# Two-layer model with three mixing branches and a gated feed-forward network

A Trainium2 kernel in Tile, and a series of changes to it. Each change is traced through the code, then its result is given.

`Weights` loads weight pieces by DMA on the sync queue. The scalar and vector engines split each one into `whi` and `wlo` tiles of six slots per tag, and `W.get` hands out these units strictly in the order of `srcs`. Each layer mixes through three branches that go by way of DRAM scratch, merges them under gates, and adds the result to the residual `x`. In the feed-forward part `pair_products` forms seven half-size products in PSUM banks, `up` applies a three-tap filter and the `AF.Silu` gate, and the down products add a group of two or three activations at a time into `x`. Tile generates all semaphores, so an access waits for the accesses it depends on, and a tile gets its slot at its first write once an earlier tile has released it.

## The inputs

The reference program's inputs, by name, type and shape:

~~~text
x_prompt: float32 [1, 512, 1024]
x_sample: float32 [1, 256, 1024]
norm_mix: float32 [2, 1024]
w_in: float32 [2, 1024, 7696]
gate_bias: float32 [2, 3072]
ssd_conv_w: float32 [2, 5, 1024]
ssd_conv_b: float32 [2, 1024]
ssd_dt_bias: float32 [2, 2, 8]
ssd_a_log: float32 [2, 2, 8]
ssd_d: float32 [2, 8]
ssd_norm: float32 [2, 512]
ret_theta: float32 [2, 2, 4]
na_rpb: float32 [2, 8, 15, 31]
w_branch: float32 [2, 3, 512, 1024]
w_out: float32 [2, 1024, 1024]
norm_ffn: float32 [2, 1024]
ffn_w_up: float32 [2, 1024, 5632]
ffn_conv_w: float32 [2, 3, 5632]
ffn_conv_b: float32 [2, 5632]
ffn_w_down: float32 [2, 2816, 1024]
norm_final: float32 [1024]
~~~

## The kernel

This version passes the check below. Parts that the changes do not touch are left out, as marked.

~~~python
import numpy as np
import concourse.bass as bass
import concourse.tile as tile
from concourse import mybir
F32 = mybir.dt.float32
F32R = mybir.dt.float32r
I32 = mybir.dt.int32
AF = mybir.ActivationFunctionType
OP = mybir.AluOpType
P = 128
D = 1024
NK = D // P
DEPTH = 2
TP = 512
TS = 256
T = TP + TS
NT = T // P
FF = 2816
NFF = FF // P
EPS = 1e-6
NEG = -1e30
ROWS_P = 8
GW = 64
XBC_TILES = (4, 5, 6, 7, 0, 1, 2, 3)
C_Z, C_XBC, C_DT, C_RQ, C_RV, C_RG = 0, 512, 1536, 1552, 2064, 2576
C_NQ, C_NK, C_NV, C_GATE = 3088, 3600, 4112, 4624
O_CW, O_CB, O_GB, O_DTB, O_AL, O_SD, O_TH, O_THP, O_FW, O_FB, O_SN = (
    0, 40, 48, 72, 88, 104, 112, 120, 124, 256, 300)
NPAR = 812
DOWN_GROUPS = tuple(tuple(range(a, b)) for a, b in zip((0, 3, 6, 9, 12, 15, 18, 20), (3, 6, 9, 12, 15, 18, 20, 22)))
TH = T // 2
def _fpiece(w, c0):
    return w[:, c0:c0 + P].reshape(NK, P, P).transpose(1, 0, 2).reshape(P, D)
def _pair(w, c0, c1):
    a, b = _fpiece(w, c0), _fpiece(w, c1)
    yield np.concatenate([a[:, :512], b[:, 512:]], 1)
    yield np.concatenate([b[:, :512], a[:, 512:]], 1)
def _tpieces(w, c0):
    for j in range(NK // 2):
        yield w[j * 2 * P:(j + 1) * 2 * P, c0:c0 + 512].reshape(2, P, 512).transpose(1, 0, 2).reshape(P, D)
def _na_bias(rpb):
    cols = np.arange(GW)
    start = np.clip(cols - 8, 0, GW - 16)
    L, H = rpb.shape[:2]
    padded = np.concatenate([rpb.reshape(L, H, -1), np.full((L, H, 1), NEG, rpb.dtype)], -1)
    none = padded.shape[-1] - 1
    out = np.full((6, P, 256), none, np.int64)
    for u in range(6):
        if u < 4:
            q = [(r, 16 * u + c) for r in range(8) for c in range(16)]
            blocks = [(0, 8), (8, 24), (24, 40), (40, 56), (56, 64)][u:u + 2]
            k = [(r, c) for a, b in blocks for r in range(8) for c in range(a, b)]
        else:
            q = [(r, c) for r in range(2 * (u - 4), 2 * (u - 4) + 2) for c in range(GW)]
            k = [(r, c) for r in range(4) for c in range(GW)]
# ... lines 56 to 59 left out
        ok = (k[None, :, 1] >= s) & (k[None, :, 1] < s + 16)
        out[u, :, :len(k)] = np.where(ok, dr * 31 + np.clip(dc, 0, 30), none)
    b = padded[:, :, out]
    b = b.reshape(L, 4, 2, 6, P, 256).transpose(0, 3, 1, 4, 2, 5)
    return np.ascontiguousarray(b.reshape(L, 6, 4, P, 512))
def _params(i):
    L = DEPTH
    out = np.zeros((L, P, NPAR), np.float32)
    def feat(a, n):
        return a.reshape(n, P, -1).transpose(1, 0, 2).reshape(P, -1)
    for l in range(L):
        o = out[l]
# ... lines 72 to 84 left out
        o[:, O_SN:O_SN + 512] = i["ssd_norm"][l][None]
    return out
def layout(i):
    i = {k: np.asarray(v) for k, v in i.items()}
    wp, wz = [], []
    for l in range(DEPTH):
        w = i["w_in"][l]
        dz = np.concatenate([w[:, C_DT:C_DT + 16], w[:, C_Z:C_Z + 512]], 1)
        for s in range(2):
            for j in range(2):
                wz.append(dz[j * 512:(j + 1) * 512, s * 264:(s + 1) * 264]
                          .reshape(4, P, 264).transpose(1, 0, 2).reshape(P, 1056))
        for t in XBC_TILES:
            wp.append(_fpiece(w, C_XBC + t * P))
        for c in (C_RQ, C_RV, C_RG):
            wp.extend(_tpieces(w, c))
        for t in range(8):
            wp.append(_fpiece(w, C_NQ + t * P))
        wp.extend(_tpieces(w, C_NV))
        for t in range(24):
            wp.append(_fpiece(w, C_GATE + t * P))
        for b in range(3):
            wb = i["w_branch"][l, b]
            for m in range(0, 8, 2):
                wp.append(wb[:, m * P:(m + 2) * P].reshape(4, P, 2, P).transpose(1, 2, 0, 3).reshape(P, D))
        for h in range(2):
            wp.extend(_tpieces(i["w_out"][l], h * 512))
        wu, wd = i["ffn_w_up"][l], i["ffn_w_down"][l]
        for g in DOWN_GROUPS:
            for f in g:
                wp.extend(_pair(wu, f * P, FF + f * P))
            for f in g:
                wp.append(wd[f * P:(f + 1) * P])
    norms = []
    for l in range(DEPTH):
        norms += [i["norm_mix"][l], i["norm_ffn"][l]]
    norms.append(i["norm_final"])
    half = 32
    inv = np.float32(1.0) / (10000.0 ** (np.arange(half) / half)).astype(np.float32)
    ang = (np.arange(TP, dtype=np.float32)[:, None] * inv[None, :]).astype(np.float32)
    cs = np.stack([np.cos(ang), np.sin(ang)], 1).astype(np.float32)
    cs = cs.reshape(4, P, 64).transpose(1, 0, 2).reshape(P, 256)
    return {
        "x": np.concatenate([i["x_prompt"].reshape(TP, D), i["x_sample"].reshape(TS, D)], 0),
        "wp": np.stack(wp),
        "wz": np.stack(wz),
        "par": _params(i),
        "norms": np.ascontiguousarray(np.broadcast_to(np.stack(norms)[:, None], (2 * DEPTH + 1, P, D))),
        "nab": _na_bias(i["na_rpb"]),
        "rot": np.ascontiguousarray(cs),
    }
class Weights:
    SLOTS = 6
    def __init__(self, tc, pool, srcs, ahead_dma=3, ahead=2):
        self.nc, self.pool = tc.nc, pool
        self.srcs = srcs
        self.units = [(j, u) for j, s in enumerate(srcs) for u in range(4 if len(s) == 2 else 1)]
        self.raw, self.ready = {}, []
        self.nd = self.ns = self.ng = self.nf = 0
        self.ad, self.ahead = ahead_dma, ahead
    def _dma(self):
        item = []
        for src, n in self.srcs[self.nd]:
            r = self.pool.tile([P, 1056], F32, name="wraw", tag="wraw", bufs=2)
            self.nc.sync.dma_start(r[:, :n], src)
            item.append(r[:, :n])
        self.raw[self.nd] = item
        self.nd += 1
    def _parts(self, r):
        n = r.shape[-1]
        hi = self.pool.tile([P, 1056], F32R, name="whi", tag="whi", bufs=self.SLOTS)
        lo = self.pool.tile([P, 1056], F32R, name="wlo", tag="wlo", bufs=self.SLOTS)
        self.nc.scalar.activation(hi[:, :n], r, AF.Copy)
        self.nc.vector.tensor_tensor(lo[:, :n], r, hi[:, :n].bitcast(F32), op=OP.subtract)
        self.ready.append((hi, lo))
        self.ns += 1
    def _split(self):
        j, u = self.units[self.ns]
        while self.nd <= j:
            self._dma()
        item = self.raw[j]
        h0, h1 = slice(0, 512), slice(512, 1024)
        add = lambda o, x, y: self.nc.vector.tensor_tensor(o, x, y, op=OP.add)
        r = item[0]
        if len(item) == 2:
            q = item[1]
            if u == 1:
                r = q[:, h1]
            elif u == 2:
                add(r[:, h1], r[:, h1], q[:, h0])
                add(q[:, h0], q[:, h0], r[:, h0])
                add(r[:, h0], r[:, h0], r[:, h1])
            elif u == 3:
                r = q
                add(q[:, h1], q[:, h1], item[0][:, h0])
        self._parts(r)
        while self.nd < min(len(self.srcs), j + 1 + self.ad):
            self._dma()
    def fill(self, ahead=None):
        n = min(len(self.units), self.nf + self.SLOTS, self.ng + (ahead or self.ahead))
        while self.ns < n:
            self._split()
    def get(self, n=1):
        self.nf = self.ng
        self.ng += n
        while self.ns < self.ng:
            self._split()
        self.fill()
        return [self.ready.pop(0) for _ in range(n)]
    def free(self, n=1):
        self.nf += n
        self.fill(self.SLOTS)
class Side:
    def __init__(self):
        self.q = []
        self.acc = 0.0
    def add(self, gen):
        self.q.append(gen)
    def _one(self):
        while self.q:
            try:
                next(self.q[0])
                return True
            except StopIteration:
                self.q.pop(0)
        return False
    def pump(self, n):
        self.acc += n
        while self.acc >= 1.0:
            self.acc -= 1.0
            if not self._one():
                self.acc = 0.0
    def drain(self):
        while self._one():
            pass
def body(tc, nc, a, depth=DEPTH, dbg=None):
    from contextlib import ExitStack
    ctx = ExitStack()
    cst = ctx.enter_context(tc.tile_pool(name="cst", bufs=1))
    wpool = ctx.enter_context(tc.tile_pool(name="wts", bufs=1))
    base = ctx.enter_context(tc.tile_pool(name="base", bufs=1))
    dram = ctx.enter_context(tc.tile_pool(name="dram", bufs=1, space=bass.MemoryType.DRAM))
    psum = ctx.enter_context(tc.tile_pool(name="psum", bufs=8, space=bass.MemoryType.PSUM))
    mm, tr = nc.tensor.matmul, nc.tensor.transpose
    act, tt, stt, ts = (nc.scalar.activation, nc.vector.tensor_tensor,
                        nc.vector.scalar_tensor_tensor, nc.vector.tensor_scalar)
    BANKS = {"acc": 4, "mx": 3, "po": 1}
    def mxbank(name="mx", tag="mx"):
        return psum.tile([P, 512], F32, name=name, tag=tag, bufs=BANKS[tag])
    ictx = ExitStack()
    ip = ictx.enter_context(tc.tile_pool(name="ints", bufs=1))
    jp = ip.tile([P, P], I32, name="jp")
    nc.gpsimd.iota(jp, pattern=[[1, P]], base=0, channel_multiplier=-1)
    masks = {}
    for n, op in (("ident", OP.is_equal), ("U", OP.is_ge), ("Y", OP.is_le)):
        m = cst.tile([P, P], F32, name="mask" + n)
# ... lines 241 to 244 left out
    for n, op in (("V", OP.is_lt), ("W", OP.is_gt)):
        m = cst.tile([P, P], F32R, name="maskr" + n)
# ... lines 247 to 249 left out
    ones = cst.tile([P, P], F32, name="ones")
    nc.vector.memset(ones, 1.0)
    coli = cst.tile([P, 1], I32, name="coli")
    nc.gpsimd.iota(coli, pattern=[[0, 1]], base=0, channel_multiplier=1)
    col = cst.tile([P, 2], F32, name="col")
    ts(col[:, 0:1], coli, -1.0, float(P - 1), op0=OP.mult, op1=OP.add)
    ts(col[:, 1:2], coli, 0.0, None, op0=OP.add)
    ictx.close()
    nhalf = cst.tile([P, 8], F32, name="nhalf")
    nc.vector.memset(nhalf, -0.5)
    rot = cst.tile([P, 4, 2, 32], F32, name="rot")
    hT = [cst.tile([P, NK, T], F32R, name="hTh"), cst.tile([P, NK, T], F32R, name="hTl")]
    srcs = []
    np_ = nz_ = 0
    per = a["wp"].shape[0] // DEPTH
    for l in range(depth):
        for _ in range(4):
            srcs.append([(a["wz"][nz_], 1056)])
            nz_ += 1
        n = per - 3 * NFF
        srcs += [[(a["wp"][np_ + j], D)] for j in range(n)]
        np_ += n
        for g in DOWN_GROUPS:
            for _ in g:
                srcs.append([(a["wp"][np_ + j], D) for j in range(2)])
                np_ += 2
            for _ in g:
                srcs.append([(a["wp"][np_], D)])
                np_ += 1
    W = Weights(tc, wpool, srcs)
    side = Side()
    def f_mm(acc, wh, wl, nk, r, parts=((0, TP), (TP, TS))):
        for c0, n in parts:
            for k in range(nk):
                o = acc[c0][:, :n]
                rh, rl = r[0][:, k, c0:c0 + n], r[1][:, k, c0:c0 + n]
                mm(o, wh[:, k, :], rh, start=(k == 0), stop=False)
                mm(o, wh[:, k, :], rl, start=False, stop=False)
                mm(o, wl[:, k, :], rh, start=False, stop=(k == nk - 1))
    def acc_tile():
        return {0: mxbank("acc", "acc"), TP: mxbank("acc", "acc")}
    RANGES = ((0, TP), (TP, TS))
    def f_job():
        (wh, wl), = W.get()
        v = lambda w: w[:, :D].rearrange("p (k c) -> p k c", c=P)
        acc = acc_tile()
        f_mm(acc, v(wh), v(wl), NK, hT)
        return acc
    def t_mm(o, t, ws, n, kper):
        ts_ = slice(t * P, (t + 1) * P)
        for k in range(NK):
            wh, wl = ws[k // kper]
            cs = slice((k % kper) * n, (k % kper) * n + n)
            mm(o, hT[0][:, k, ts_], wh[:, cs], start=(k == 0), stop=False)
            mm(o, hT[0][:, k, ts_], wl[:, cs], start=False, stop=False)
            mm(o, hT[1][:, k, ts_], wh[:, cs], start=False, stop=(k == NK - 1))
    def t_job(n, kper, evac, pump):
        ws = W.get(NK // kper)
        for t in range(NT):
            ps = mxbank("acc", "acc")
            t_mm(ps[:, :n], t, ws, n, kper)
            side.pump(pump)
            evac(t, ps)
    def split_to(dst, k0, k1, cols, ps, scale=None, eng=None):
        hi, lo = dst[0][:, k0:k1, cols], dst[1][:, k0:k1, cols]
        act(hi, ps, AF.Copy, scale=1.0 if scale is None else scale)
        if scale is None:
            tt(lo, ps, hi.bitcast(F32), op=OP.subtract)
        else:
            stt(lo, ps, scale, hi.bitcast(F32), op0=OP.mult, op1=OP.subtract)
    def st4(name):
        return base.tile([P, 1024], F32, name=name, tag="st4", bufs=2)
    def small(shape, name, bufs=4):
        return base.tile(shape, F32, name=name, tag="sm_" + name, bufs=bufs)
    def rstd_of(out, ssq, n, eps):
        w = out.shape[-1]
        nc.gpsimd.tensor_scalar(out, ssq, 1.0 / n, eps, op0=OP.mult, op1=OP.add)
        nc.gpsimd.tensor_tensor(out, out, nhalf[:, :w], op=OP.pow)
    def norm_rows(dst, x, gb):
        ssq = small([P, 1], "ssq")
        act(dst, x, AF.Square, accum_out=ssq)
        rs = small([P, 1], "rs")
        rstd_of(rs, ssq, D, EPS)
        stt(dst, x, rs, gb, op0=OP.mult, op1=OP.mult)
    def norm_to_hT(t, x, gb):
        xn = st4("xn")
        norm_rows(xn, x, gb)
        return lambda: transpose_hT(t, xn)
    def transpose_hT(t, xn):
        for half in range(2):
            ps = mxbank("tp")
            p3 = ps.rearrange("p (k c) -> p k c", c=P)
            for k in range(4):
                tr(p3[:, k, :], xn[:, (half * 4 + k) * P:(half * 4 + k + 1) * P], ident)
            split_to(hT, half * 4, half * 4 + 4, slice(t * P, (t + 1) * P), p3)
    def load_gb(i):
        gb = base.tile([P, D], F32, name="gb", tag="gb", bufs=1)
        nc.sync.dma_start(gb, a["norms"][i])
        return gb
    x_scr = dram.tile([T, D], F32, name="x_scr")
    def bc(ap, shape):
        return ap.to_broadcast(shape)
    def layer(l, x_in, prev_x):
        last = l == depth - 1
        par = base.tile([P, NPAR], F32, name="par", tag="par", bufs=1)
        mctx = ExitStack()
# ... lines 356 to 358 left out
        m = mctx.enter_context(tc.tile_pool(name=f"mix{l}", bufs=1))
        def mt(shape, name, tag, bufs, dt=F32):
            return m.tile(shape, dt, name=name, tag=tag, bufs=bufs)
        cwh = mt([P, 48], "cwh", "cwh", 1)
        ea = mt([P, 16], "ea", "ea", 1)
        gbh = base.tile([P, 24], F32, name="gbh", tag="gbh", bufs=1)
        def load_par():
            nc.sync.dma_start(par, a["par"][l])
            if l == 0:
                nc.sync.dma_start(rot.rearrange("p a b c -> p (a b c)"), a["rot"])
            ts(cwh, par[:, O_CW:O_CW + 48], 0.5, None, op0=OP.mult)
            ts(gbh, par[:, O_GB:O_GB + 24], 0.5, None, op0=OP.mult)
            act(ea, par[:, O_AL:O_AL + 16], AF.Exp)
        z_scr = dram.tile([T, 512], F32, name=f"z_scr{l}")
        xbc_scr = dram.tile([8, P, 772], F32, name=f"xbc_scr{l}")
        qk_scr = dram.tile([T, 512], F32, name=f"qk_scr{l}")
        rv_scr = dram.tile([T, 512], F32, name=f"rv_scr{l}")
        rg_scr = dram.tile([T, 512], F32, name=f"rg_scr{l}")
        nv_scr = dram.tile([T, 512], F32, name=f"nv_scr{l}")
        nqk_scr = dram.tile([8, P, T], F32, name=f"nqk_scr{l}")
        gate_scr = dram.tile([24, P, T], F32, name=f"gate_scr{l}")
        o_scr = [dram.tile([T, 512], F32, name=f"o_scr{l}_{b}") for b in range(3)]
        def silu2(dst, src):
            act(dst, src, AF.Tanh, scale=0.5)
            stt(dst, dst, 1.0, src, op0=OP.add, op1=OP.mult)
        def rows(scr, t):
            return scr[t * P:(t + 1) * P]
        dts = mt([P, NT, 16], "dts", "dts", 1)
        dtb = par[:, O_DTB:O_DTB + 16]
        def z_evac0(t, ps):
            tt(dts[:, t, :], ps[:, :16], dtb, op=OP.add)
            s = mt([P, 264], "zst", "cv", 4)
            silu2(s[:, :248], ps[:, 16:264])
            nc.sync.dma_start(rows(z_scr, t)[:, :248], s[:, :248])
        def z_evac1(t, ps):
            s = mt([P, 264], "zst", "cv", 4)
            silu2(s, ps[:, :264])
            nc.sync.dma_start(rows(z_scr, t)[:, 248:], s)
        xts = []
        if l == 0:
            for t in range(2):
                xts.append(mt([P, D], "xt", "ld4", 2))
                nc.sync.dma_start(xts[t], x_in[t * P:(t + 1) * P])
            gb = load_gb(0)
        zw = W.get(4)
        load_par()
        for tp in range(NT // 2):
            if l == 0:
                for t in (2 * tp, 2 * tp + 1):
# ... lines 408 to 411 left out
            for s_, ev in ((0, z_evac0), (1, z_evac1)):
                for t in (2 * tp, 2 * tp + 1):
                    ps = mxbank("acc", "acc")
                    t_mm(ps[:, :264], t, zw[2 * s_:2 * s_ + 2], 264, 4)
                    ev(t, ps)
        def conv_evac(i, acc):
            pad = mt([P, 776], "pad", "cv", 4)
            nc.vector.memset(pad[:, 0:2], 0.0)
# ... lines 420 to 433 left out
        def ssd():
            N = NT * 16
# ... lines 436 to 453 left out
            lar = [m.tile([P, NT, 16], F32R, name=n, tag=n, bufs=1) for n in ("lah", "lal")]
# ... lines 455 to 469 left out
            def load(c):
                xt = mt([P, 8, P], "xt8", "ld4", 2)
                o = c * P + (4 if c >= 4 else 0)
                nc.sync.dma_start(xt, xbc_scr[:, :, o:o + P].rearrange("t p c -> p t c"))
                return xt
            def tokens(xt):
                ps = mxbank("xsT")
                for k in range(4):
                    tr(ps[:, k * P:(k + 1) * P], xt[:, 4 + k, :], ident)
                xs = mt([P, 512], "xs", "tok", 2)
                act(xs, ps, AF.Copy)
                ps = mxbank("bT")
                for k in range(2):
                    tr(ps[:, k * P:(k + 1) * P], xt[:, k, :], ident)
                b = mt([P, 256], "btok", "tb", 2)
                act(b, ps[:, :256], AF.Copy)
                return xs, b
            def state(xs, b, d, c, prev, tag, bufs):
                xw = mt([P, 8, 64], "xw", "rx", 3)
                tt(xw, xs.rearrange("p (h c) -> p h c", c=64), bc(ex[:, d, c, :, None], [P, 8, 64]), op=OP.mult)
# ... lines 490 to 509 left out
            for c in range(NT):
# ... lines 511 to 524 left out
                for g in range(2):
                    xp = mxbank("xp")
                    for d, (mk, lm) in enumerate(((mU, "V"), (mY, "W"))):
                        for q in range(2):
                            ra = m.tile([P, 4, P], F32R, name="ra", tag="rx", bufs=3)
# ... lines 530 to 592 left out
        def copy_evac(scr):
            def f(t, ps):
                s = mt([P, 512], "cst", "cv", 4)
                act(s, ps, AF.Copy)
                nc.sync.dma_start(rows(scr, t), s)
            return f
        def silu_evac(scr):
            def f(t, ps):
                s = mt([P, 512], "cst", "cv", 4)
                silu2(s, ps)
                nc.sync.dma_start(rows(scr, t), s)
            return f
        PUMP = 2.0
# ... lines 606 to 608 left out
        def ret():
# ... lines 610 to 612 left out
            ii = m.tile([P, 2, P], I32, name="ii", tag="e", bufs=2)
# ... lines 614 to 638 left out
            R = [mt([P, 4, P], "R", "pb", 6) for _ in range(NT)]
# ... lines 640 to 715 left out
        side.add(ret())
        def nq_evac(i, acc):
            s = mt([P, T], "nst", "cv", 4)
            src = acc[0].rearrange("p (r c) -> p r c", c=GW)
# ... lines 720 to 734 left out
        VB = ((0, 8), (8, 24), (24, 40), (40, 56), (56, 64))
        def na():
            vb = {}
            def v_block(j):
                if j not in vb:
                    v = mt([P, 512], "nv", "nv", 3)
                    if j < 5:
                        c0, c1 = VB[j]
                        src = nv_scr[:TP].rearrange("(r c) f -> r c f", c=GW)[:, c0:c1]
                        nc.sync.dma_start(v[:8 * (c1 - c0)], src)
                    else:
                        nc.sync.dma_start(v, nv_scr[TP + (j - 5) * P:TP + (j - 4) * P])
                    vb[j] = v
                return vb[j]
# ... lines 749 to 812 left out
        def gate(i, pool, tag):
            acc = f_job()
            g = pool.tile([P, T], F32, name="gst", tag=tag, bufs=4)
            for c0, n in RANGES:
                act(g[:, c0:c0 + n], acc[c0][:, :n], AF.Tanh, bias=gbh[:, i:i + 1], scale=0.5)
            nc.sync.dma_start(gate_scr[i], g)
        NG1 = 18
        for i in range(NG1):
            gate(i, m, "cv")
            side.pump(2 * PUMP)
        side.drain()
        mctx.close()
        bctx = ExitStack()
        bp = bctx.enter_context(tc.tile_pool(name=f"br{l}", bufs=1))
        merged = bp.tile([P, 8, T], F32, name="merged")
        oT0 = [bp.tile([P, 4, T], F32R, name=n) for n in ("oT0h", "oT0l")]
        oT = [(oT0, 0), (hT, 0), (hT, 4)]
        def load_o(b):
            dst, k0 = oT[b]
            for t in range(NT):
                ot = bp.tile([P, 512], F32, name="ot", tag="ot", bufs=3)
                nc.sync.dma_start(ot, o_scr[b][t * P:(t + 1) * P])
                ps = mxbank("oT")
                p3 = ps.rearrange("p (k c) -> p k c", c=P)
                for k in range(4):
                    tr(p3[:, k, :], ot[:, k * P:(k + 1) * P], ident)
                split_to(dst, k0, k0 + 4, slice(t * P, (t + 1) * P), p3)
                yield
        side.add(load_o(0))
        for i in range(NG1, 24):
            gate(i, bp, "g")
            side.pump(1.5)
        side.drain()
        if dbg is not None:
            dbg(nc, l, dict(z=z_scr, xbc=xbc_scr, qk=qk_scr, rv=rv_scr, rg=rg_scr, nv=nv_scr, nqk=nqk_scr,
                            gate=gate_scr, o0=o_scr[0], o1=o_scr[1], o2=o_scr[2]))
        for b in range(3):
            dst, k0 = oT[b]
            r = [h[:, k0:k0 + 4, :] for h in dst]
            if b < 2:
                side.add(load_o(b + 1))
            for mp in range(4):
                (wh, wl), = W.get()
                v = lambda w: w[:, :D].rearrange("p (m k c) -> p m k c", m=2, c=P)
                for mi in range(2):
                    mo = mp * 2 + mi
                    g = bp.tile([P, T], F32, name="g", tag="g", bufs=4)
                    nc.sync.dma_start(g, gate_scr[b * 8 + mo])
                    acc = acc_tile()
                    f_mm(acc, v(wh)[:, mi], v(wl)[:, mi], 4, r)
                    dst_ = merged[:, mo, :] if b == 0 else g
                    for c0, n in RANGES:
                        stt(dst_[:, c0:c0 + n], g[:, c0:c0 + n], 1.0, acc[c0][:, :n], op0=OP.add, op1=OP.mult)
                    if b > 0:
                        tt(merged[:, mo, :], merged[:, mo, :], g, op=OP.add)
                    side.pump(1)
            side.drain()
        for k in range(8):
            for c0, n in ((0, TP), (TP, TS)):
                split_to(hT, k, k + 1, slice(c0, c0 + n), merged[:, k:k + 1, c0:c0 + n], scale=0.5)
        bctx.close()
        fctx = ExitStack()
        fp = fctx.enter_context(tc.tile_pool(name=f"ffn{l}", bufs=1))
        x = fp.tile([P, NT, D], F32, name="x")
        E = [fp.tile([P, 3, 4, TH], F32R, name=n) for n in ("Eh", "El")]
        lo_, hi_ = slice(0, TH), slice(TH, T)
        R = {"11": [h[:, 0:4, lo_] for h in hT], "21": [h[:, 4:8, lo_] for h in hT],
             "t1": [h[:, 0:4, hi_] for h in hT], "22n": [h[:, 4:8, hi_] for h in hT]}
        for j, n in enumerate(("t2", "t3n", "t4n")):
            R[n] = [e[:, j] for e in E]
        kept = {}
        def ftile(name, tag, bufs=1, dt=F32):
            return fp.tile([P, T], dt, name=name, tag=tag, bufs=bufs)
        def quad(t, xn):
            cs = slice((t % 3) * P, (t % 3) * P + P)
            ps = []
            for half in range(2):
                p3 = mxbank("tp").rearrange("p (k c) -> p k c", c=P)
                for k in range(4):
                    tr(p3[:, k, :], xn[:, (half * 4 + k) * P:(half * 4 + k + 1) * P], ident)
                ps.append(p3)
            f3 = lambda f: f[:, :512].rearrange("p (k c) -> p k c", c=P)
            def put(name, src, scale=None):
                hi, lo = (r[:, :, cs] for r in R[name])
                act(hi, src, AF.Copy, scale=scale or 1.0)
                if scale is None:
                    tt(lo, src, hi.bitcast(F32), op=OP.subtract)
                else:
                    stt(lo, src, scale, hi.bitcast(F32), op0=OP.mult, op1=OP.subtract)
            if t < 3:
                kept[t] = [f3(ftile("f11", "ah", 4)), f3(ftile("f21", "al", 4))]
                for half, name in ((0, "11"), (1, "21")):
                    put(name, ps[half])
                    act(kept[t][half], ps[half], AF.Copy)
                return
            f11, f21 = kept[t - 3]
            t1, t2, t3, f22 = (f3(ftile(n, n)) for n in ("rv", "rg", "uv", "ug"))
            act(f22, ps[1], AF.Copy)
            tt(t1, ps[0], f11, op=OP.subtract)
            put("t1", t1)
            tt(t2, f22, t1, op=OP.subtract)
            put("t2", t2)
            tt(t3, ps[0], f22, op=OP.subtract)
            put("t3n", t3)
            put("22n", ps[1], -1.0)
            tt(t1, f21, t2, op=OP.subtract)
            put("t4n", t1)
        for t in range(NT):
            nc.sync.dma_start(x[:, t, :], x_in[t * P:(t + 1) * P])
        gb2 = load_gb(2 * l + 1)
        todo = []
        for half in range(2):
            ws = W.get(4)
            cs = slice(half * 512, half * 512 + 512)
            for t in (0, 3, 1, 4, 2, 5):
                ps = mxbank("wo")
                t_mm(ps, t, ws, 512, 2)
                tt(x[:, t, cs], x[:, t, cs], ps, op=OP.add)
                if half == 1:
                    for f in todo:
                        f()
                    xn = st4("xn")
                    norm_rows(xn, x[:, t, :], gb2)
                    todo = [lambda t=t, xn=xn: quad(t, xn)]
        if dbg is not None:
            dbg(nc, l, dict(x1=x))
        def prod(bank, w, r, first):
            for k in range(4):
                o = bank[:, :TH]
                mm(o, w[0][:, k, :], r[0][:, k, :], start=first and k == 0, stop=False, skip_group_check=True)
                mm(o, w[0][:, k, :], r[1][:, k, :], start=False, stop=False, skip_group_check=True)
                mm(o, w[1][:, k, :], r[0][:, k, :], start=False, stop=k == 3, skip_group_check=True)
        def pair_products(v, g):
            wa, wd, wb, wc = W.get(4)
            cut = lambda w, o: tuple(x[:, o:o + 512].rearrange("p (k c) -> p k c", c=P) for x in w)
            w = {"11": cut(wa, 0), "22": cut(wa, 512), "12": cut(wd, 0),
                 "s2": cut(wb, 0), "s1": cut(wb, 512), "s3": cut(wc, 0), "s4": cut(wc, 512)}
            X, Y, Z = (mxbank("acc", "acc") for _ in range(3))
            c = [b[:, :TH] for b in (X, Y, Z)]
            prod(X, w["11"], R["11"], True)
            act(g[:, lo_], c[0], AF.Copy)
            prod(Y, w["s2"], R["t2"], True)
            tt(v[:, hi_], c[1], g[:, lo_], op=OP.subtract)
            prod(Z, w["s1"], R["t1"], True)
            W.free()
            prod(Y, w["s3"], R["t3n"], False)
            tt(g[:, hi_], c[1], g[:, lo_], op=OP.subtract)
            tt(g[:, hi_], c[2], g[:, hi_], op=OP.add)
            prod(X, w["12"], R["21"], False)
            W.free()
            act(v[:, lo_], c[0], AF.Copy)
            prod(Z, w["s4"], R["22n"], False)
            W.free()
            stt(v[:, hi_], c[2], -1.0, v[:, hi_], op0=OP.mult, op1=OP.subtract)
            prod(Y, w["22"], R["t4n"], False)
            W.free()
            tt(g[:, lo_], c[1], g[:, lo_], op=OP.subtract)
        def up(i):
            raw = [ftile("rv", "rv"), ftile("rg", "rg")]
            pair_products(*raw)
            us = []
            for s in range(2):
                r, u = raw[s], ftile("u", ("uv", "ug")[s])
                f = i + NFF * s
                w = lambda j: par[:, O_FW + f * 3 + j:O_FW + f * 3 + j + 1]
                act(u, r, AF.Identity, scale=w(1), bias=par[:, O_FB + f:O_FB + f + 1])
                for c0, n in RANGES:
                    stt(u[:, c0 + 1:c0 + n], r[:, c0:c0 + n - 1], w(0), u[:, c0 + 1:c0 + n],
                        op0=OP.mult, op1=OP.add)
                    stt(u[:, c0:c0 + n - 1], r[:, c0 + 1:c0 + n], w(2), u[:, c0:c0 + n - 1],
                        op0=OP.mult, op1=OP.add)
                us.append(u)
            act(us[1], us[1], AF.Silu)
            tt(us[0], us[0], us[1], op=OP.mult)
            ah, al = ftile("ah", "ah", 4, F32R), ftile("al", "al", 4, F32R)
            act(ah, us[0], AF.Copy)
            tt(al, us[0], ah.bitcast(F32), op=OP.subtract)
            return ah, al
        ups = []
        for gi, g in enumerate(DOWN_GROUPS):
            if gi == 0:
                for f in todo:
                    f()
            acts = [up(i) for i in g]
            ws = W.get(len(g))
            for t in range(NT):
                tsl = slice(t * P, (t + 1) * P)
                for half in range(2):
                    cs = slice(half * 512, half * 512 + 512)
                    ps = mxbank("dn")
                    n = len(g)
                    for j in range(n):
                        (ah, al), (wh, wl) = acts[j], ws[j]
                        mm(ps, ah[:, tsl], wh[:, cs], start=(j == 0), stop=False)
                        mm(ps, ah[:, tsl], wl[:, cs], start=False, stop=False)
                        mm(ps, al[:, tsl], wh[:, cs], start=False, stop=(j == n - 1))
                    tt(x[:, t, cs], x[:, t, cs], ps, op=OP.add)
                if gi == len(DOWN_GROUPS) - 1 and not last:
                    nc.sync.dma_start(x_scr[tsl], x[:, t, :])
                    if t == 0:
                        gbn, todo = load_gb(2 * l + 2), []
                    for f in todo:
                        f()
                    todo = [norm_to_hT(t, x[:, t, :], gbn)]
        if not last:
            for f in todo:
                f()
        return x, fctx
    x_in, prev = a["x"], None
    for l in range(depth):
        prev = layer(l, x_in, prev)
        x_in = x_scr
    x, fctx = prev
    gb = load_gb(2 * DEPTH)
    for t in range(NT):
        y = st4("yo")
        norm_rows(y, x[:, t, :], gb)
        dst = a["y_prompt"][0, t * P:(t + 1) * P] if t < 4 else a["y_sample"][0, (t - 4) * P:(t - 3) * P]
        nc.sync.dma_start(dst, y)
    fctx.close()
    ctx.close()
def kernel(**inputs):
    import concourse.bacc as bacc
    from concourse.bass_utils import run_bass_kernel_spmd
    arrays = layout(inputs)
    nc = bacc.Bacc("TRN2", target_bir_lowering=False, num_devices=1, dynamic_dma_scratch_size=1024)
    aps = {n: nc.dram_tensor(n, v.shape, mybir.dt.from_np(v.dtype), kind="ExternalInput").ap()
           for n, v in arrays.items()}
    outs = {"y_prompt": (1, TP, D), "y_sample": (1, TS, D)}
    for n, s in outs.items():
        aps[n] = nc.dram_tensor(n, s, F32, kind="ExternalOutput").ap()
    with tile.TileContext(nc, schedule_with_timeline_sim=True) as tc:
        body(tc, nc, aps)
    r = run_bass_kernel_spmd(nc, [arrays], core_ids=[0])
    return tuple(r.results[0][n] for n in outs)
~~~

## The check

Each version is built for the chip and then run in the instruction-level simulator with its race detector on. The run must end, and the outputs must be finite and agree with the reference within bounds. A version can fail by a data race (a PSUM bank conflict among them), a semaphore race, a deadlock, NaN or inf, wrong values, a read of memory that it has not written, or a refusal by the build. The simulator fills memory that was never written with NaN and refuses most reads of bytes that still belong to an earlier tile. Tile gives a tile its slot at its first write; tiles of one tag take their slots in the order in which the code first writes them, while other ready work may be reordered; a deadlock over slots is found when the kernel is built.

## Change 1, to the kernel above

~~~diff
--- before.py
+++ after.py
@@ -981,33 +981,63 @@
                         op0=OP.mult, op1=OP.add)
                     stt(u[:, c0:c0 + n - 1], r[:, c0 + 1:c0 + n], w(2), u[:, c0:c0 + n - 1],
                         op0=OP.mult, op1=OP.add)
-                us.append(u)
+                us.insert(0, u)
             act(us[1], us[1], AF.Silu)
             tt(us[0], us[0], us[1], op=OP.mult)
             ah, al = ftile("ah", "ah", 4, F32R), ftile("al", "al", 4, F32R)
             act(ah, us[0], AF.Copy)
             tt(al, us[0], ah.bitcast(F32), op=OP.subtract)
             return ah, al
-        ups = []
+        fin = {}
+        def final(t, half):
+            if t == half == 0:
+                fin["gb"] = load_gb(2 * DEPTH)
+            if half == 0:
+                fin["y"], fin["ssq"] = st4("yo"), small([P, 2], "ssq2")
+            y, ssq, xt = fin["y"], fin["ssq"], x[:, t, :]
+            cs = slice(half * 512, half * 512 + 512)
+            act(y[:, cs], xt[:, cs], AF.Square, accum_out=ssq[:, half:half + 1])
+            if half == 0:
+                return
+            rs = small([P, 1], "rs")
+            tt(rs, ssq[:, 0:1], ssq[:, 1:2], op=OP.add)
+            rstd_of(rs, rs, D, EPS)
+            dst = a["y_prompt"][0, t * P:(t + 1) * P] if t < 4 else a["y_sample"][0, (t - 4) * P:(t - 3) * P]
+            for c in ((slice(0, D),) if t < NT - 1 else (slice(0, 512), slice(512, D))):
+                stt(xt[:, c], xt[:, c], rs, fin["gb"][:, c], op0=OP.mult, op1=OP.mult)
+                nc.sync.dma_start(dst[:, c], xt[:, c])
+        for f in todo:
+            f()
+        nxt = [up(DOWN_GROUPS[0][0])]
         for gi, g in enumerate(DOWN_GROUPS):
-            if gi == 0:
-                for f in todo:
-                    f()
-            acts = [up(i) for i in g]
-            ws = W.get(len(g))
-            for t in range(NT):
+            acts = nxt + [up(i) for i in g[1:]]
+            nxt = [up(DOWN_GROUPS[gi + 1][0])] if gi + 1 < len(DOWN_GROUPS) else []
+            ws, n, end = W.get(len(g)), len(g), gi == len(DOWN_GROUPS) - 1
+            units = [(t, slice(half * 512, half * 512 + 512)) for t in range(NT) for half in range(2)]
+            def part(ps, u, js):
+                tsl, cs = slice(u[0] * P, u[0] * P + P), u[1]
+                for j in js:
+                    (ah, al), (wh, wl) = acts[j], ws[j]
+                    mm(ps, ah[:, tsl], wh[:, cs], start=(j == 0), stop=False)
+                    mm(ps, ah[:, tsl], wl[:, cs], start=False, stop=False)
+                    mm(ps, al[:, tsl], wh[:, cs], start=False, stop=(j == n - 1))
+            early = [mxbank("dn", tag) for tag in ("mx", "acc", "mx", "acc", "mx", "acc")] if end else []
+            for ps, u in zip(early, units):
+                part(ps, u, range(n - 1))
+            for i, (t, cs) in enumerate(units):
+                if i < len(early):
+                    ps = early[i]
+                    part(ps, (t, cs), (n - 1,))
+                else:
+                    ps = mxbank("dn")
+                    part(ps, (t, cs), range(n))
+                tt(x[:, t, cs], x[:, t, cs], ps, op=OP.add)
+                if end and last:
+                    final(t, cs.start // 512)
+                if cs.start == 0:
+                    continue
                 tsl = slice(t * P, (t + 1) * P)
-                for half in range(2):
-                    cs = slice(half * 512, half * 512 + 512)
-                    ps = mxbank("dn")
-                    n = len(g)
-                    for j in range(n):
-                        (ah, al), (wh, wl) = acts[j], ws[j]
-                        mm(ps, ah[:, tsl], wh[:, cs], start=(j == 0), stop=False)
-                        mm(ps, ah[:, tsl], wl[:, cs], start=False, stop=False)
-                        mm(ps, al[:, tsl], wh[:, cs], start=False, stop=(j == n - 1))
-                    tt(x[:, t, cs], x[:, t, cs], ps, op=OP.add)
-                if gi == len(DOWN_GROUPS) - 1 and not last:
+                if end and not last:
                     nc.sync.dma_start(x_scr[tsl], x[:, t, :])
                     if t == 0:
                         gbn, todo = load_gb(2 * l + 2), []
@@ -1022,13 +1052,7 @@
     for l in range(depth):
         prev = layer(l, x_in, prev)
         x_in = x_scr
-    x, fctx = prev
-    gb = load_gb(2 * DEPTH)
-    for t in range(NT):
-        y = st4("yo")
-        norm_rows(y, x[:, t, :], gb)
-        dst = a["y_prompt"][0, t * P:(t + 1) * P] if t < 4 else a["y_sample"][0, (t - 4) * P:(t - 3) * P]
-        nc.sync.dma_start(dst, y)
+    fctx = prev[1]
     fctx.close()
     ctx.close()
 def kernel(**inputs):
~~~

The change builds `us` by inserting at the front, runs the next group's first `up` before the current down products, opens the last group's down products early in six banks, and moves the final norm into that loop. Two things are to be checked: whether `us[1]` holds the `s = 1` half when `AF.Silu` is applied, and whether the `W.get` calls take pieces in the order in which `srcs` lists them.

In `up`, `for s in range(2)` makes the `s = 0` half first, and `us.insert(0, u)` then puts the `s = 1` half in front of it. At `act(us[1], us[1], AF.Silu)` entry 1 is the `s = 0` half. That fault alters values only, which are compared after the run ends.

Counting units from a layer's first FFN pair, `srcs` gives 0 to 11 to pairs 0, 1 and 2, then 12 to 14 to three down pieces, then 15 to 18 to pair 3. The first three `up` calls take 0 to 11. The `up(3)` behind `nxt` takes 12 to 15, all 1024 columns wide, and `W.get(len(g))` takes 16 to 18.

Unit 16 has `u == 1`, so `r = q[:, h1]` and `_parts` writes 512 columns of its `whi` tile. For the second entry of `units`, `part` reads `wh[:, cs]` of `ws[0]` over columns 512 to 1023. In that slot, one of six, those bytes still belong to an earlier `whi` tile. The read is refused in the first group, before any output exists.

Verdict: it reads memory that it has not written, or goes out of bounds.

Result: the version read memory that it had not written, or went out of bounds.

~~~text
RuntimeError: Attempt to read data for sbuf tensor whi_7786 (id: 940) accessed memory that's potentially conflicting with
  - whi_7625 (line 155, 
~~~

## Change 2, to the kernel above

~~~diff
--- before.py
+++ after.py
@@ -29,6 +29,16 @@
 NPAR = 812
 DOWN_GROUPS = tuple(tuple(range(a, b)) for a, b in zip((0, 3, 6, 9, 12, 15, 18, 20), (3, 6, 9, 12, 15, 18, 20, 22)))
 TH = T // 2
+def _ffn_order():
+    ups = [f for g in DOWN_GROUPS for f in g]
+    n = 0
+    for g in DOWN_GROUPS:
+        while n < min(g[-1] + 2, len(ups)):
+            yield 0, ups[n]
+            n += 1
+        for f in g:
+            yield 1, f
+FFN_ORDER = tuple(_ffn_order())
 def _fpiece(w, c0):
     return w[:, c0:c0 + P].reshape(NK, P, P).transpose(1, 0, 2).reshape(P, D)
 def _pair(w, c0, c1):
@@ -110,11 +120,11 @@
         for h in range(2):
             wp.extend(_tpieces(i["w_out"][l], h * 512))
         wu, wd = i["ffn_w_up"][l], i["ffn_w_down"][l]
-        for g in DOWN_GROUPS:
-            for f in g:
+        for kind, f in FFN_ORDER:
+            if kind:
+                wp.append(wd[f * P:(f + 1) * P])
+            else:
                 wp.extend(_pair(wu, f * P, FF + f * P))
-            for f in g:
-                wp.append(wd[f * P:(f + 1) * P])
     norms = []
     for l in range(DEPTH):
         norms += [i["norm_mix"][l], i["norm_ffn"][l]]
@@ -168,9 +178,9 @@
         r = item[0]
         if len(item) == 2:
             q = item[1]
-            if u == 1:
+            if u == 2:
                 r = q[:, h1]
-            elif u == 2:
+            elif u == 1:
                 add(r[:, h1], r[:, h1], q[:, h0])
                 add(q[:, h0], q[:, h0], r[:, h0])
                 add(r[:, h0], r[:, h0], r[:, h1])
@@ -269,13 +279,9 @@
         n = per - 3 * NFF
         srcs += [[(a["wp"][np_ + j], D)] for j in range(n)]
         np_ += n
-        for g in DOWN_GROUPS:
-            for _ in g:
-                srcs.append([(a["wp"][np_ + j], D) for j in range(2)])
-                np_ += 2
-            for _ in g:
-                srcs.append([(a["wp"][np_], D)])
-                np_ += 1
+        for kind, f in FFN_ORDER:
+            srcs.append([(a["wp"][np_ + j], D) for j in range(1 if kind else 2)])
+            np_ += 1 if kind else 2
     W = Weights(tc, wpool, srcs)
     side = Side()
     def f_mm(acc, wh, wl, nk, r, parts=((0, TP), (TP, TS))):
@@ -943,35 +949,38 @@
                 mm(o, w[0][:, k, :], r[1][:, k, :], start=False, stop=False, skip_group_check=True)
                 mm(o, w[1][:, k, :], r[0][:, k, :], start=False, stop=k == 3, skip_group_check=True)
         def pair_products(v, g):
-            wa, wd, wb, wc = W.get(4)
+            wa, wb, wd, wc = W.get(4)
             cut = lambda w, o: tuple(x[:, o:o + 512].rearrange("p (k c) -> p k c", c=P) for x in w)
             w = {"11": cut(wa, 0), "22": cut(wa, 512), "12": cut(wd, 0),
                  "s2": cut(wb, 0), "s1": cut(wb, 512), "s3": cut(wc, 0), "s4": cut(wc, 512)}
             X, Y, Z = (mxbank("acc", "acc") for _ in range(3))
-            c = [b[:, :TH] for b in (X, Y, Z)]
+            V = mxbank("acc", "po")
+            cx, cy, cz, cv = (b[:, :TH] for b in (X, Y, Z, V))
+            tmp = st4("pu")
+            p1, u = tmp[:, :TH], tmp[:, 512:512 + TH]
             prod(X, w["11"], R["11"], True)
-            act(g[:, lo_], c[0], AF.Copy)
+            act(p1, cx, AF.Copy)
             prod(Y, w["s2"], R["t2"], True)
-            tt(v[:, hi_], c[1], g[:, lo_], op=OP.subtract)
-            prod(Z, w["s1"], R["t1"], True)
+            tt(u, cy, p1, op=OP.subtract)
+            prod(V, w["22"], R["t4n"], True)
             W.free()
             prod(Y, w["s3"], R["t3n"], False)
-            tt(g[:, hi_], c[1], g[:, lo_], op=OP.subtract)
-            tt(g[:, hi_], c[2], g[:, hi_], op=OP.add)
+            tt(g[:, hi_], cy, p1, op=OP.subtract)
+            tt(g[:, lo_], cv, g[:, hi_], op=OP.add)
+            prod(Z, w["s1"], R["t1"], True)
+            tt(g[:, hi_], cz, g[:, hi_], op=OP.add)
+            W.free()
             prod(X, w["12"], R["21"], False)
+            act(v[:, lo_], cx, AF.Copy)
             W.free()
-            act(v[:, lo_], c[0], AF.Copy)
             prod(Z, w["s4"], R["22n"], False)
+            stt(v[:, hi_], cz, -1.0, u, op0=OP.mult, op1=OP.subtract)
             W.free()
-            stt(v[:, hi_], c[2], -1.0, v[:, hi_], op0=OP.mult, op1=OP.subtract)
-            prod(Y, w["22"], R["t4n"], False)
-            W.free()
-            tt(g[:, lo_], c[1], g[:, lo_], op=OP.subtract)
         def up(i):
             raw = [ftile("rv", "rv"), ftile("rg", "rg")]
             pair_products(*raw)
             us = []
-            for s in range(2):
+            for s in (1, 0):
                 r, u = raw[s], ftile("u", ("uv", "ug")[s])
                 f = i + NFF * s
                 w = lambda j: par[:, O_FW + f * 3 + j:O_FW + f * 3 + j + 1]
@@ -981,7 +990,7 @@
                         op0=OP.mult, op1=OP.add)
                     stt(u[:, c0:c0 + n - 1], r[:, c0 + 1:c0 + n], w(2), u[:, c0:c0 + n - 1],
                         op0=OP.mult, op1=OP.add)
-                us.append(u)
+                us.insert(0, u)
             act(us[1], us[1], AF.Silu)
             tt(us[0], us[0], us[1], op=OP.mult)
             ah, al = ftile("ah", "ah", 4, F32R), ftile("al", "al", 4, F32R)
~~~

The change orders the FFN weights by `FFN_ORDER` in `layout` and `srcs`, swaps the middle two split units, reworks `pair_products` around a fourth bank `V` and a scratch tile, and reverses the loop over `s`. Two things are to be checked: whether the `DOWN_GROUPS` loop calls `up` and `W.get` in the sequence of `FFN_ORDER`, and whether `_split` yields units matching `wa, wb, wd, wc`.

For group (0, 1, 2) the loop runs `acts = [up(i) for i in g]`, three calls of `W.get(4)`, and then `ws = W.get(len(g))`. `_ffn_order` runs its `while` up to `min(g[-1] + 2, len(ups))` = 4, so it lists pairs 0 to 3 before down pieces 0 to 2. Units 0 to 15 are therefore pairs and 16 to 18 are down pieces. The `up` calls use 0 to 11, and `W.get` with 3 hands out 12, 13 and 14, which belong to pair 3. The loop does not follow `FFN_ORDER`.

`_split` yields `item[0]`, its sums, `q[:, h1]` and `q`, which match `wa, wb, wd, wc`. Only the third is 512 columns wide, and `cut(wd, 0)` reads no further. Unit 14 is such a third unit, now standing as `ws[2]`. With `half` = 1 and `j` = 2, `wh[:, cs]` reads columns 512 to 1023 of a `whi` tile that wrote only 0 to 511. Those bytes still belong to the slot's earlier `whi` tile, so the read is refused.

Verdict: it reads memory that it has not written, or goes out of bounds.

Result: the version read memory that it had not written, or went out of bounds.

~~~text
RuntimeError: Attempt to read data for sbuf tensor whi_7738 (id: 934) accessed memory that's potentially conflicting with
  - whi_7511 (line 165, 
~~~

## Change 3, to the kernel above

~~~diff
--- before.py
+++ after.py
@@ -29,6 +29,16 @@
 NPAR = 812
 DOWN_GROUPS = tuple(tuple(range(a, b)) for a, b in zip((0, 3, 6, 9, 12, 15, 18, 20), (3, 6, 9, 12, 15, 18, 20, 22)))
 TH = T // 2
+def _ffn_order():
+    ups = [f for g in DOWN_GROUPS for f in g]
+    n = 0
+    for g in DOWN_GROUPS:
+        while n < min(g[-1] + 2, len(ups)):
+            yield 0, ups[n]
+            n += 1
+        for f in g:
+            yield 1, f
+FFN_ORDER = tuple(_ffn_order())
 def _fpiece(w, c0):
     return w[:, c0:c0 + P].reshape(NK, P, P).transpose(1, 0, 2).reshape(P, D)
 def _pair(w, c0, c1):
@@ -110,11 +120,11 @@
         for h in range(2):
             wp.extend(_tpieces(i["w_out"][l], h * 512))
         wu, wd = i["ffn_w_up"][l], i["ffn_w_down"][l]
-        for g in DOWN_GROUPS:
-            for f in g:
+        for kind, f in FFN_ORDER:
+            if kind:
+                wp.append(wd[f * P:(f + 1) * P])
+            else:
                 wp.extend(_pair(wu, f * P, FF + f * P))
-            for f in g:
-                wp.append(wd[f * P:(f + 1) * P])
     norms = []
     for l in range(DEPTH):
         norms += [i["norm_mix"][l], i["norm_ffn"][l]]
@@ -168,9 +178,9 @@
         r = item[0]
         if len(item) == 2:
             q = item[1]
-            if u == 1:
+            if u == 2:
                 r = q[:, h1]
-            elif u == 2:
+            elif u == 1:
                 add(r[:, h1], r[:, h1], q[:, h0])
                 add(q[:, h0], q[:, h0], r[:, h0])
                 add(r[:, h0], r[:, h0], r[:, h1])
@@ -943,35 +953,38 @@
                 mm(o, w[0][:, k, :], r[1][:, k, :], start=False, stop=False, skip_group_check=True)
                 mm(o, w[1][:, k, :], r[0][:, k, :], start=False, stop=k == 3, skip_group_check=True)
         def pair_products(v, g):
-            wa, wd, wb, wc = W.get(4)
+            wa, wb, wd, wc = W.get(4)
             cut = lambda w, o: tuple(x[:, o:o + 512].rearrange("p (k c) -> p k c", c=P) for x in w)
             w = {"11": cut(wa, 0), "22": cut(wa, 512), "12": cut(wd, 0),
                  "s2": cut(wb, 0), "s1": cut(wb, 512), "s3": cut(wc, 0), "s4": cut(wc, 512)}
             X, Y, Z = (mxbank("acc", "acc") for _ in range(3))
-            c = [b[:, :TH] for b in (X, Y, Z)]
+            V = mxbank("acc", "po")
+            cx, cy, cz, cv = (b[:, :TH] for b in (X, Y, Z, V))
+            tmp = st4("pu")
+            p1, u = tmp[:, :TH], tmp[:, 512:512 + TH]
             prod(X, w["11"], R["11"], True)
-            act(g[:, lo_], c[0], AF.Copy)
+            act(p1, cx, AF.Copy)
             prod(Y, w["s2"], R["t2"], True)
-            tt(v[:, hi_], c[1], g[:, lo_], op=OP.subtract)
-            prod(Z, w["s1"], R["t1"], True)
+            tt(u, cy, p1, op=OP.subtract)
+            prod(V, w["22"], R["t4n"], True)
             W.free()
             prod(Y, w["s3"], R["t3n"], False)
-            tt(g[:, hi_], c[1], g[:, lo_], op=OP.subtract)
-            tt(g[:, hi_], c[2], g[:, hi_], op=OP.add)
+            tt(g[:, hi_], cy, p1, op=OP.subtract)
+            tt(g[:, lo_], cv, g[:, hi_], op=OP.add)
+            prod(Z, w["s1"], R["t1"], True)
+            tt(g[:, hi_], cz, g[:, hi_], op=OP.add)
+            W.free()
             prod(X, w["12"], R["21"], False)
+            act(v[:, lo_], cx, AF.Copy)
             W.free()
-            act(v[:, lo_], c[0], AF.Copy)
             prod(Z, w["s4"], R["22n"], False)
+            stt(v[:, hi_], cz, -1.0, u, op0=OP.mult, op1=OP.subtract)
             W.free()
-            stt(v[:, hi_], c[2], -1.0, v[:, hi_], op0=OP.mult, op1=OP.subtract)
-            prod(Y, w["22"], R["t4n"], False)
-            W.free()
-            tt(g[:, lo_], c[1], g[:, lo_], op=OP.subtract)
         def up(i):
             raw = [ftile("rv", "rv"), ftile("rg", "rg")]
             pair_products(*raw)
             us = []
-            for s in range(2):
+            for s in (1, 0):
                 r, u = raw[s], ftile("u", ("uv", "ug")[s])
                 f = i + NFF * s
                 w = lambda j: par[:, O_FW + f * 3 + j:O_FW + f * 3 + j + 1]
@@ -981,19 +994,19 @@
                         op0=OP.mult, op1=OP.add)
                     stt(u[:, c0:c0 + n - 1], r[:, c0 + 1:c0 + n], w(2), u[:, c0:c0 + n - 1],
                         op0=OP.mult, op1=OP.add)
-                us.append(u)
+                us.insert(0, u)
             act(us[1], us[1], AF.Silu)
             tt(us[0], us[0], us[1], op=OP.mult)
             ah, al = ftile("ah", "ah", 4, F32R), ftile("al", "al", 4, F32R)
             act(ah, us[0], AF.Copy)
             tt(al, us[0], ah.bitcast(F32), op=OP.subtract)
             return ah, al
-        ups = []
+        for f in todo:
+            f()
+        nxt = [up(DOWN_GROUPS[0][0])]
         for gi, g in enumerate(DOWN_GROUPS):
-            if gi == 0:
-                for f in todo:
-                    f()
-            acts = [up(i) for i in g]
+            acts = nxt + [up(i) for i in g[1:]]
+            nxt = [up(DOWN_GROUPS[gi + 1][0])] if gi + 1 < len(DOWN_GROUPS) else []
             ws = W.get(len(g))
             for t in range(NT):
                 tsl = slice(t * P, (t + 1) * P)
~~~

The change packs `wp` by `FFN_ORDER`, runs one `up` of the next group before each group's down products, and reworks `pair_products` with a new unit order and a bank `V`. Two things are to be checked: whether the four `ah` and `al` slots cover every activation live at once, and whether `srcs` lists pairs and single pieces in the sequence in which `layout` appends them.

Tags `ah` and `al` have 4 slots each. Three activations of group 0 stand in `acts` and one in `nxt`, and `up(4)` comes after the down products that read the first three. The `kept` tiles of these tags are last read by the quads that end with `for f in todo:` before `up(0)`. Four slots cover all that is live.

`layout` appends pairs 0 to 3 as pieces 0 to 7, then downs 0 to 2 as pieces 8 to 10. `srcs` still lists three pairs, three singles, three pairs: pieces 6, 7 and 8 become singles, and 9 and 10 a pair. In units, 12 to 14 are singles and 15 to 18 that pair. `up(3)` takes 12 to 15, all 1024 columns wide, and `W.get(len(g))` takes 16, 17 and 18.

Unit 17 is `u == 2`, `r = q[:, h1]`, so only 512 columns of its `whi` tile are written. With `j` = 1 and `half` = 1, `wh[:, cs]` reads columns 512 to 1023, which still belong to an earlier `whi` tile in that slot. The read is refused.

Verdict: it reads memory that it has not written, or goes out of bounds.

Result: the version read memory that it had not written, or went out of bounds.

~~~text
RuntimeError: Attempt to read data for sbuf tensor whi_7813 (id: 945) accessed memory that's potentially conflicting with
  - whi_7630 (line 165, 
~~~

## Change 4, to the kernel above

This one passes the check and is taken as given; a later change starts from it.

~~~diff
--- before.py
+++ after.py
@@ -29,6 +29,16 @@
 NPAR = 812
 DOWN_GROUPS = tuple(tuple(range(a, b)) for a, b in zip((0, 3, 6, 9, 12, 15, 18, 20), (3, 6, 9, 12, 15, 18, 20, 22)))
 TH = T // 2
+def _ffn_order():
+    ups = [f for g in DOWN_GROUPS for f in g]
+    n = 0
+    for g in DOWN_GROUPS:
+        while n < min(g[-1] + 2, len(ups)):
+            yield 0, ups[n]
+            n += 1
+        for f in g:
+            yield 1, f
+FFN_ORDER = tuple(_ffn_order())
 def _fpiece(w, c0):
     return w[:, c0:c0 + P].reshape(NK, P, P).transpose(1, 0, 2).reshape(P, D)
 def _pair(w, c0, c1):
@@ -110,11 +120,11 @@
         for h in range(2):
             wp.extend(_tpieces(i["w_out"][l], h * 512))
         wu, wd = i["ffn_w_up"][l], i["ffn_w_down"][l]
-        for g in DOWN_GROUPS:
-            for f in g:
+        for kind, f in FFN_ORDER:
+            if kind:
+                wp.append(wd[f * P:(f + 1) * P])
+            else:
                 wp.extend(_pair(wu, f * P, FF + f * P))
-            for f in g:
-                wp.append(wd[f * P:(f + 1) * P])
     norms = []
     for l in range(DEPTH):
         norms += [i["norm_mix"][l], i["norm_ffn"][l]]
@@ -168,9 +178,9 @@
         r = item[0]
         if len(item) == 2:
             q = item[1]
-            if u == 1:
+            if u == 2:
                 r = q[:, h1]
-            elif u == 2:
+            elif u == 1:
                 add(r[:, h1], r[:, h1], q[:, h0])
                 add(q[:, h0], q[:, h0], r[:, h0])
                 add(r[:, h0], r[:, h0], r[:, h1])
@@ -269,13 +279,9 @@
         n = per - 3 * NFF
         srcs += [[(a["wp"][np_ + j], D)] for j in range(n)]
         np_ += n
-        for g in DOWN_GROUPS:
-            for _ in g:
-                srcs.append([(a["wp"][np_ + j], D) for j in range(2)])
-                np_ += 2
-            for _ in g:
-                srcs.append([(a["wp"][np_], D)])
-                np_ += 1
+        for kind, f in FFN_ORDER:
+            srcs.append([(a["wp"][np_ + j], D) for j in range(1 if kind else 2)])
+            np_ += 1 if kind else 2
     W = Weights(tc, wpool, srcs)
     side = Side()
     def f_mm(acc, wh, wl, nk, r, parts=((0, TP), (TP, TS))):
@@ -943,35 +949,38 @@
                 mm(o, w[0][:, k, :], r[1][:, k, :], start=False, stop=False, skip_group_check=True)
                 mm(o, w[1][:, k, :], r[0][:, k, :], start=False, stop=k == 3, skip_group_check=True)
         def pair_products(v, g):
-            wa, wd, wb, wc = W.get(4)
+            wa, wb, wd, wc = W.get(4)
             cut = lambda w, o: tuple(x[:, o:o + 512].rearrange("p (k c) -> p k c", c=P) for x in w)
             w = {"11": cut(wa, 0), "22": cut(wa, 512), "12": cut(wd, 0),
                  "s2": cut(wb, 0), "s1": cut(wb, 512), "s3": cut(wc, 0), "s4": cut(wc, 512)}
             X, Y, Z = (mxbank("acc", "acc") for _ in range(3))
-            c = [b[:, :TH] for b in (X, Y, Z)]
+            V = mxbank("acc", "po")
+            cx, cy, cz, cv = (b[:, :TH] for b in (X, Y, Z, V))
+            tmp = st4("pu")
+            p1, u = tmp[:, :TH], tmp[:, 512:512 + TH]
             prod(X, w["11"], R["11"], True)
-            act(g[:, lo_], c[0], AF.Copy)
+            act(p1, cx, AF.Copy)
             prod(Y, w["s2"], R["t2"], True)
-            tt(v[:, hi_], c[1], g[:, lo_], op=OP.subtract)
-            prod(Z, w["s1"], R["t1"], True)
+            tt(u, cy, p1, op=OP.subtract)
+            prod(V, w["22"], R["t4n"], True)
             W.free()
             prod(Y, w["s3"], R["t3n"], False)
-            tt(g[:, hi_], c[1], g[:, lo_], op=OP.subtract)
-            tt(g[:, hi_], c[2], g[:, hi_], op=OP.add)
+            tt(g[:, hi_], cy, p1, op=OP.subtract)
+            tt(g[:, lo_], cv, g[:, hi_], op=OP.add)
+            prod(Z, w["s1"], R["t1"], True)
+            tt(g[:, hi_], cz, g[:, hi_], op=OP.add)
+            W.free()
             prod(X, w["12"], R["21"], False)
+            act(v[:, lo_], cx, AF.Copy)
             W.free()
-            act(v[:, lo_], c[0], AF.Copy)
             prod(Z, w["s4"], R["22n"], False)
+            stt(v[:, hi_], cz, -1.0, u, op0=OP.mult, op1=OP.subtract)
             W.free()
-            stt(v[:, hi_], c[2], -1.0, v[:, hi_], op0=OP.mult, op1=OP.subtract)
-            prod(Y, w["22"], R["t4n"], False)
-            W.free()
-            tt(g[:, lo_], c[1], g[:, lo_], op=OP.subtract)
         def up(i):
             raw = [ftile("rv", "rv"), ftile("rg", "rg")]
             pair_products(*raw)
             us = []
-            for s in range(2):
+            for s in (1, 0):
                 r, u = raw[s], ftile("u", ("uv", "ug")[s])
                 f = i + NFF * s
                 w = lambda j: par[:, O_FW + f * 3 + j:O_FW + f * 3 + j + 1]
@@ -981,19 +990,19 @@
                         op0=OP.mult, op1=OP.add)
                     stt(u[:, c0:c0 + n - 1], r[:, c0 + 1:c0 + n], w(2), u[:, c0:c0 + n - 1],
                         op0=OP.mult, op1=OP.add)
-                us.append(u)
+                us.insert(0, u)
             act(us[1], us[1], AF.Silu)
             tt(us[0], us[0], us[1], op=OP.mult)
             ah, al = ftile("ah", "ah", 4, F32R), ftile("al", "al", 4, F32R)
             act(ah, us[0], AF.Copy)
             tt(al, us[0], ah.bitcast(F32), op=OP.subtract)
             return ah, al
-        ups = []
+        for f in todo:
+            f()
+        nxt = [up(DOWN_GROUPS[0][0])]
         for gi, g in enumerate(DOWN_GROUPS):
-            if gi == 0:
-                for f in todo:
-                    f()
-            acts = [up(i) for i in g]
+            acts = nxt + [up(i) for i in g[1:]]
+            nxt = [up(DOWN_GROUPS[gi + 1][0])] if gi + 1 < len(DOWN_GROUPS) else []
             ws = W.get(len(g))
             for t in range(NT):
                 tsl = slice(t * P, (t + 1) * P)
~~~

## Change 5, to the kernel above

~~~diff
--- before.py
+++ after.py
@@ -981,7 +981,7 @@
                         op0=OP.mult, op1=OP.add)
                     stt(u[:, c0:c0 + n - 1], r[:, c0 + 1:c0 + n], w(2), u[:, c0:c0 + n - 1],
                         op0=OP.mult, op1=OP.add)
-                us.append(u)
+                us.insert(0, u)
             act(us[1], us[1], AF.Silu)
             tt(us[0], us[0], us[1], op=OP.mult)
             ah, al = ftile("ah", "ah", 4, F32R), ftile("al", "al", 4, F32R)
~~~

The change replaces `us.append(u)` with `us.insert(0, u)` in `up`, leaving the loop over `s` and the lines after it as they were. Two things are to be checked: whether `us[1]` is the half to which the reference applies the activation when `AF.Silu` runs, and whether the single `uv` and `ug` slots are released before the next `up` first writes them.

The loop `for s in range(2)` makes `u` for `s = 0` under tag `uv`, then for `s = 1` under tag `ug`. With `us.insert(0, u)` the list is first [s = 0] and then [s = 1, s = 0]. `act(us[1], us[1], AF.Silu)` therefore runs on the `s = 0` half, built from `v`. The kernel above passes with `us.append(u)`, where entry 1 is the `s = 1` half built from `g`, so the reference gates with that half. The product in `us[0]` is not symmetric: for v = 1 and g = -1 the required v·silu(g) is -0.269, while this version forms g·silu(v) = -0.731.

The slots cause no trouble. The `uv` tile is last read by `tt(us[0], us[0], us[1], op=OP.mult)`, and the `ug` tile by the two lines that write `ah` and `al`. All of these stand before the next `up`, need nothing from it, and release one slot per tag. Every `up` of both layers carries the swapped gate over all T columns, so both outputs come out wrong.

Verdict: it gives wrong values.

Result: the version gave wrong values.

~~~text
output 0 (1, 512, 1024): relative error 1.104e+00 (under 2e-2 is asked for); farthest at (0, 364, 481): -30.34276580810547 for 15.295061111450195
output 1 (1, 256, 1024): relative error 1.106e+00 (under 2e-2 is asked for); farthest at (0, 53, 217): 17.72934913635254 for -22.805347442626953
~~~

## Change 6, on top of change 4

~~~diff
--- before.py
+++ after.py
@@ -980,7 +980,7 @@
             raw = [ftile("rv", "rv"), ftile("rg", "rg")]
             pair_products(*raw)
             us = []
-            for s in (1, 0):
+            for s in range(2):
                 r, u = raw[s], ftile("u", ("uv", "ug")[s])
                 f = i + NFF * s
                 w = lambda j: par[:, O_FW + f * 3 + j:O_FW + f * 3 + j + 1]
~~~

The change makes the loop over `s` in `up` run as `range(2)` instead of `(1, 0)`, keeping `us.insert(0, u)` and the reworked `pair_products`. Two things are to be checked: whether the single `rv` and `rg` slots are released in time for the next `pair_products` to write `g` and `v`, and whether `us[1]` holds the `s = 1` half when `AF.Silu` is applied.

`ftile` gives `rv` and `rg` one slot each. Their readers in `up` are one `act` with `AF.Identity` and four `stt` instructions for each half, all written before the next `up`. That next `pair_products` first writes `g` at `tt(g[:, hi_], cy, p1, op=OP.subtract)` and `v` at `act(v[:, lo_], cx, AF.Copy)`. With `range(2)` the `rg` tile is now read second, so its slot opens later, but its readers need nothing from the next `up`. The writers wait and no circle forms.

The list starts empty. `s = 0` gives [s = 0], and `us.insert(0, u)` for `s = 1` gives [s = 1, s = 0], so `us[1]` is the `s = 0` half, built from `v`. In the version it starts from, the order `(1, 0)` with the same insert left the `s = 1` half at entry 1, as `us.append(u)` does in the kernel above. `AF.Silu` now falls on `v` instead of `g`. For v = 1 and g = -1 the product is -0.731 where -0.269 is due, in all 22 `up` calls of each layer, so both outputs are wrong.

Verdict: it gives wrong values.

Result: the version gave wrong values.

~~~text
output 0 (1, 512, 1024): relative error 1.104e+00 (under 2e-2 is asked for); farthest at (0, 364, 481): -30.342761993408203 for 15.295061111450195
output 1 (1, 256, 1024): relative error 1.106e+00 (under 2e-2 is asked for); farthest at (0, 53, 217): 17.72934913635254 for -22.805347442626953
~~~
